# A change to a kernel

A Trainium2 kernel in Tile. Each change is traced through the code before it is run; then its result is given, and at the end why.

## The inputs

From the reference program:

~~~python
D_MODEL = 1024
BATCH = 1
SEQ = 256
DEPTH = 2
GRID_W = 64
CTX_LEN = 256
HEAD_DIM = 64
BLK = 128
WINDOW = 128
ROPE_THETA = 10000.0
EPS = 1e-6
NEG = -1e30
N_HEADS_A = 8
N_KV_A = 2
GROUP_A = N_HEADS_A // N_KV_A
N_HEADS_B = 8
N_KV_B = 2
GROUP_B = N_HEADS_B // N_KV_B
QA_W = N_HEADS_A * HEAD_DIM
KVA_W = N_KV_A * HEAD_DIM
QB_W = N_HEADS_B * HEAD_DIM
KVB_W = N_KV_B * HEAD_DIM
IN_AB = QA_W + 2 * KVA_W + QB_W + 2 * KVB_W
AB_SPLITS = (QA_W, QA_W + KVA_W, QA_W + 2 * KVA_W, QA_W + 2 * KVA_W + QB_W, QA_W + 2 * KVA_W + QB_W + KVB_W)
MIX_AB = QA_W + QB_W
N_HEADS_C = 8
DV_C = 2 * HEAD_DIM
IN_C = 3 * N_HEADS_C * DV_C
MIX_C = N_HEADS_C * DV_C
N_GROUPS = 4
EXPERTS_PER_GROUP = 8
N_EXPERTS = N_GROUPS * EXPERTS_PER_GROUP
TOP_K = 2
D_EXPERT = 512
N_EVEN = (DEPTH + 1) // 2
N_ODD = DEPTH // 2
NSA_HEADS = 8
NSA_KV_GROUPS = 2
NSA_HEAD_DIM = 64
NSA_BRANCHES = 3
CMP_BLOCK = 32
CMP_STRIDE = 16
CMP_HIDDEN = 256
SEL_BLOCK = 64
N_SELECT = 16
N_LOCAL = 2
MLA_HEADS = 8
def setup_inputs(seed=0):
    out = dict(first_inputs(seed))
    for name, value in second_inputs(seed + 1).items():
        if name != "x":
            out[name + "_2"] = value
    return out
def setup_inputs(seed=0):
    import zlib
    import numpy as np
    out = dict(_drawn_inputs(seed))
    spreads = {}
    factors = {'norm_mix': 3.235,
     'qn_a': 8.0,
     'kn_a': 8.0,
     'sink_a': 8.0,
     'qn_b': 8.0,
     'kn_b': 8.0,
     'qn_c': 6.568,
     'kn_c': 6.87,
     'lam_c': 2.722,
     'b_group': 5.61,
     'b_expert': 8.0,
     'cmp_pos_k_2': 7.8,
     'mla_q_norm_2': 8.0,
     'mla_kv_norm_2': 3.194,
     'nsa_out_norm_2': 4.353,
     'mla_out_norm_2': 4.192,
     'mlp_norm_2': 2.843}
    for name, (base, spread) in spreads.items():
        noise = np.random.default_rng([zlib.crc32(name.encode()), seed]).standard_normal(out[name].shape)
        drawn = base * np.exp(spread * noise) if base else spread * noise
        out[name] = __import__('jax').numpy.asarray(drawn.astype(out[name].dtype))
    for name, factor in factors.items():
        out[name] = (out[name] * factor).astype(out[name].dtype)
    return out
~~~

## The kernel

This version passes the check below. Parts that the changes do not touch are left out, as marked.

~~~python
import math
from contextlib import ExitStack
import numpy as np
import concourse.bass as bass
import concourse.tile as tile
from concourse import mybir
F32 = mybir.dt.float32
F32R = mybir.dt.float32r
BF = mybir.dt.bfloat16
I32 = mybir.dt.int32
AF = mybir.ActivationFunctionType
ALU = mybir.AluOpType
# ... lines 13 to 15 left out
P = 128
D = 1024
KT = D // P
EPS = 1e-6
NEG = -1e30
def shape_constants():
    f = np.float32
    p = np.arange(P)
    cols, off = [], {}
# ... lines 25 to 45 left out
    off["kept"] = (0, sum(c.shape[1] for c in cols))
# ... lines 47 to 59 left out
    return np.ascontiguousarray(np.concatenate(cols, 1)), off
CONST, COFF = shape_constants()
HOW = ["av ap", "f", "av ap", "f"]
PHOW = "av ap"
OHOW = "av"
FILL0 = ["av ap"]*8
FILL1 = ["av ap"]*5
FILL2 = ["av ap"]*3
def merge(*streams):
    live = [[0, n, g] for g, n in streams if n]
    while live:
        s = min(live, key=lambda x: (x[0] + 0.5) / x[1])
        s[0] += 1
        try:
# ... lines 74 to 80 stand in the diff
        self.tc, self.nc, self.I, self.out, self.ctx = tc, tc.nc, I, out, ctx
        self.n = 0
        self.pro = []
        self.slots()
    def pool(self, name, bufs=1, space=None, ctx=None):
        kw = {} if space is DRAM else {"reuse_waits": "tile"}
        if space is not None:
            kw["space"] = space
        return (ctx or self.ctx).enter_context(self.tc.tile_pool(name=name, bufs=bufs, **kw))
    def t(self, pool, shape, dt=F32, tag=None, bufs=None):
        self.n += 1
        kw = {} if bufs is None else {"bufs": bufs}
        return pool.tile(list(shape), dt, tag=tag or f"u{self.n}", name=f"{tag or 'u'}_{self.n}", **kw)
    def setup(self, tmp):
        nc, I = self.nc, self.I
# ... lines 96 to 98 left out
        more = self.t(tmp, [P, CONST.shape[1] - o3])
# ... lines 100 to 104 left out
        nc.scalar.dma_start(out=more, in_=I["const"][:, o3:])
# ... lines 106 to 108 left out
        self.x = [self.t(self.cp, [P, D]) for _ in range(4)]
# ... lines 110 to 112 left out
        self.ident = self.c("ident")
# ... lines 114 to 121 left out
        more = {nm: more[:, COFF[nm][0] - o3:COFF[nm][0] - o3 + P] for nm in ("causal", "anti", "tri")}
# ... lines 123 to 143 left out
        nc, I = self.nc, self.I
# ... lines 145 to 153 left out
        self.ring = self.pool("ring")
# ... lines 155 to 159 left out
    def setup2(self):
        nc, I = self.nc, self.I
# ... lines 162 to 175 left out
        nc.tensor.transpose(tp[:, :64], rows[:64, 0, :], self.ident[:64, :64])
# ... lines 177 to 181 left out
    def psum(self, ctx, **bufs):
        self.n += 1
        self.ps, self.pb = self.pool(f"ps{self.n}", space=PSUM, ctx=ctx), bufs
# ... lines 185 to 189 left out
    def table(self, pool, *names):
        o = COFF[names[0]][0]
        t = self.t(pool, [P, COFF[names[-1]][0] + COFF[names[-1]][1] - o])
        self.nc.sync.dma_start(out=t, in_=self.I["const"][:, o:o + t.shape[1]])
        return [t[:, COFF[n][0] - o:COFF[n][0] - o + COFF[n][1]].rearrange("p (t d) -> p t d", t=2) for n in names]
    BASE = {"raw": 4, "wh": 4, "wl": 4}
    def slots(self, pool=None, raw=0, wh=0, wl=0):
        self.xpool, self.more, self.turn = pool, {"raw": raw, "wh": wh, "wl": wl}, {}
    def slot(self, kind, dt=F32R):
        if kind == "raw" and self.pro:
            return self.pro.pop(0)
        base, more = self.BASE[kind], self.more[kind]
        i = self.turn[kind] = (self.turn.get(kind, -1) + 1) % (base + more)
# ... lines 203 to 209 stand in the diff
        out, how = [], (how or "").split()
        for n, k0 in enumerate(range(0, nk, g)):
            k = min(g, nk - k0)
            raw = self.slot("raw", F32)[:, :k * cols]
            nc.sync.dma_start(out=raw.rearrange("p (k f) -> p k f", k=k),
                              in_=ap[k0 * P:(k0 + k) * P, :].rearrange("(k p) f -> p k f", p=P))
            if not how:
# ... lines 217 to 223 stand in the diff
                nc.vector.tensor_copy(wh, raw)
            (nc.vector if lo == "v" else nc.gpsimd).tensor_tensor(out=wl, in0=raw, in1=wh.bitcast(F32), op=ALU.subtract)
            for i in range(k):
                c = slice(i * cols, (i + 1) * cols)
                out.append((wh[:, c], wl[:, c]))
        return out
    def w1(self, tag, bufs=2, dt=F32):
        return self.t(self.wk, [P, 256], dt, tag=tag, bufs=bufs)
    def w2(self, dt=F32, tag="w2", bufs=None):
        return self.t(self.wk, [P, 512], dt, tag=tag, bufs=bufs or self.n2)
    def split(self, hi, lo, src, psum=False):
        self.nc.scalar.activation(hi, src, AF.Copy)
        self.nc.vector.tensor_tensor(out=lo, in0=src, in1=hi.bitcast(F32), op=ALU.subtract)
    def mm3(self, o, xh, xl, wh, wl, start, stop):
        mm = self.nc.tensor.matmul
        mm(o, xh, wh, start=start, stop=False)
        mm(o, xh, wl, start=False, stop=False)
        mm(o, xl, wh, start=False, stop=stop)
# ... lines 242 to 252 left out
    def mod_chunk(self, l, n, how="av", tags=("f", "f")):
# ... lines 254 to 300 left out
    def row_rstd(self, xt, tag="junk"):
        nc = self.nc
        junk = self.w2(tag=tag, bufs=1).bitcast(BF)
        ssq = self.t(self.sm, [P, 1], tag="ssq", bufs=4)
        nc.scalar.activation(junk, xt, AF.Square, accum_out=ssq)
# ... lines 306 to 309 left out
        for xt in xs:
# ... lines 311 to 349 left out
    def norm_split(self, xs, A, B, pool, tag=None):
        h, lo = ([self.t(pool, [P, 2, 256], F32R, tag=tag, bufs=16 if tag else None) for _ in range(4)] for _ in range(2))
# ... lines 352 to 357 left out
    def mixer_ab(self):
        nc, I = self.nc, self.I
        es = ExitStack()
        self.sm = self.pool(f"sm{self.n}", ctx=es)
        self.psum(es, s=3, tp=2, o=1, pa=1, f=1)
# ... lines 363 to 369 left out
        oT = [[self.t(ap, [P, 4, 256], tag="oT", bufs=4) for _ in range(2)] for _ in range(2)]
# ... lines 371 to 384 left out
        self.wk, self.n2 = self.pool("abn", ctx=e2), 2
# ... lines 386 to 392 left out
        self.wk = self.pool("abq", ctx=e2)
        ak=ap; wo=self.wk
        QT, KTT, VT, scq = {}, {}, {}, {}
        w1 = lambda: self.t(self.wk, [P, 256], tag="w1", bufs=6)
        def sumsq(ps, nh, tag):
            sq = w1()[:, :nh * 64].rearrange("p (h d) -> p h d", h=nh)
# ... lines 399 to 402 left out
        def rope_gain(ps, nh, gi, tt):
# ... lines 404 to 407 left out
            t1 = w1()[:, :nh * 64].rearrange("p (h d) -> p h d", h=nh)
# ... lines 409 to 416 left out
        def qproc(ps, ab, g, tt):
# ... lines 418 to 421 left out
            hl = self.w2(F32R, "hl").rearrange("p (h d) -> p h d", h=4)
# ... lines 423 to 431 left out
        def kvproc(ps, ab, tt):
# ... lines 433 to 435 left out
            hl = self.w2(F32R, "hl").rearrange("p (h v d) -> p h v d", h=2, v=4)
# ... lines 437 to 454 left out
        def project(ab, tag):
            for j in range(3):
                c0 = 768 * ab + (512, 0, 256)[j]
                ws = self.weights(w_in[:, c0:c0 + 256], PHOW)
                for tt in range(4):
                    acc = self.P(tag)[:, 0:256]
                    h, lo = hT[tt // 2]
# ... lines 462 to 470 left out
        def attend(ab, units):
            ktT, vt = KTT[ab], VT[ab]
            for g, tt in units:
                k0, nk = (0, 4) if tt < 2 else (2, 2)
                qt, sc = QT[ab, g, tt], scq[ab, g, tt]
                who = tt // 2
                for hp in range(2):
# ... lines 478 to 501 left out
                    pr = [self.w2(tag="pr", bufs=4)[:, :nk * P] for _ in range(2)]
# ... lines 503 to 542 left out
        hl = {}
# ... lines 544 to 549 left out
        def output(who):
            gates = parts(who)
            oh, ol = hl[who]
            for n in range(2):
                ws = self.weights(w_out[:, n * 512:n * 512 + 512], OHOW)
                for i in range(2):
                    acc = self.P("s")
                    for k in range(KT):
                        self.mm3(acc, oh[k // 2][:, k % 2, i * P:(i + 1) * P], ol[k // 2][:, k % 2, i * P:(i + 1) * P],
                                 *ws[k], k == 0, k == KT - 1)
                    cs = slice(n * 512, n * 512 + 512)
                    t_ = self.w2(tag="hl")
                    nc.vector.tensor_tensor(out=t_, in0=acc, in1=gates[n], op=ALU.mult)
                    xt = self.x[2 * who + i]
                    nc.gpsimd.tensor_tensor(out=xt[:, cs], in0=xt[:, cs], in1=t_, op=ALU.add)
                    yield
# ... lines 566 to 569 left out
    def mixer_c(self):
        nc, I = self.nc, self.I
        lam_init = 0.8 - 0.6 * math.exp(-0.3)
        es = ExitStack()
        self.sm = self.pool(f"sm{self.n}", ctx=es)
        ap = self.pool("mc", ctx=es)
        self.psum(es, mm=2, tp=2, o=2)
        en = ExitStack()
        self.wk, self.n2 = self.pool("mcn", ctx=en), 2
        V = nc.vector
# ... lines 580 to 589 left out
        V.tensor_tensor(out=lp, in0=lamv[:, 0:4:2, :], in1=lamv[:, 1:4:2, :], op=ALU.mult)
        ls = self.t(ap, [P, 2])
        V.tensor_reduce(out=ls, in_=lp, axis=AX.X, op=ALU.add)
        nc.scalar.activation(ls, ls, AF.Exp)
        nlam = self.t(ap, [P, 1])
        V.tensor_tensor(out=nlam, in0=ls[:, 1:2], in1=ls[:, 0:1], op=ALU.subtract)
# ... lines 596 to 610 left out
        en = ExitStack()
        self.wk = wk = self.pool("mcw", ctx=en)
        oTh = self.t(ap, [P, KT, 256], F32R)
        oTl = self.t(ap, [P, KT, 256], F32R)
        def qk(ps, gi, tt, hl):
            sq = self.t(wk, [P, 4, 64], tag="w1", bufs=3)
# ... lines 617 to 623 left out
            else:
                t1 = self.t(wk, [P, 4, 64], tag="w1", bufs=3)
# ... lines 626 to 642 left out
        Q = {}
        def project(qi):
            kT = self.t(ap, [P, 4, 512], F32R, tag="kT", bufs=2)
            vt = self.t(ap, [P, 4, 2, 256], F32R, tag="vt", bufs=2)
            qT, sc = [], []
# ... lines 648 to 677 left out
        def attend(qi):
            qT, sc, kT, vt = Q.pop(qi)
            for tt in range(2):
                os = self.t(wk, [P, 2, P], tag="os", bufs=2)
                for j in range(2):
# ... lines 683 to 691 left out
                    pr = [self.w2(tag="pr", bufs=4) for _ in range(2)]
# ... lines 693 to 710 left out
                sq = self.t(wk, [P, 2, P], tag="w1", bufs=3)
# ... lines 712 to 728 left out
        self.wk = self.pool("mco", ctx=es)
        gate = self.gate_row(1, 2, 0, self.slot("raw", F32))
        self.out_proj(I["w_out_c"][0], oTh, oTl, gate)
        es.close()
    def out_proj(self, w, oh, ol, gate):
        nc = self.nc
        for n in range(2):
# ... lines 736 to 738 left out
            for i in range(2):
                for k in range(KT):
                    self.mm3(acc[:, i, :], oh[:, k, i * P:(i + 1) * P], ol[:, k, i * P:(i + 1) * P], *ws[k], k == 0, k == KT - 1)
                xt = self.x[i]
# ... lines 743 to 748 left out
    def moe(self, l, whos):
        nc, I, tc = self.nc, self.I, self.tc
        es = ExitStack()
        self.sm = self.pool(f"sm{self.n}", ctx=es)
        self.wk = wk = self.pool("moew", ctx=es)
        hTs = {who: self.t(wk, [P, 2, KT, P], tag="xp", bufs=2) for who in reversed(whos)}
        xs = [self.t(wk, [P, 512], tag=tag, bufs=2) for tag in ("hs", "ys") for _ in range(2)]
        mp = self.pool("moe", ctx=es)
        self.psum(es, mm=2, tp=3, o=1)
        NT = 2 * len(whos)
# ... lines 759 to 761 left out
        hh = [self.t(mp, [P, NT, D], F32R) for _ in range(2)]
        new_acc = lambda: [self.t(mp, [P, D], tag="acc", bufs=NT) for _ in range(NT)]
        pl = self.P("o")[:, :NT * 36].rearrange("p (t f) -> p t f", t=NT)
# ... lines 765 to 775 left out
        V, tt_, ts_, stt = nc.vector, nc.vector.tensor_tensor, nc.vector.tensor_scalar, nc.vector.scalar_tensor_tensor
        def red(x, op, shape=()):
# ... lines 778 to 819 left out
        oh = [first(de)]
        de2 = st(8, tag="d8", bufs=2)
        stt(de2, oh[0], NEG, de, op0=ALU.mult, op1=ALU.add)
# ... lines 823 to 834 left out
        pc = self.P("o")[:, :NT * 32].rearrange("p (t f) -> p t f", t=NT)
# ... lines 836 to 924 left out
        V.tensor_reduce(out=cmax, in_=cnt, axis=AX.X, op=ALU.max)
# ... lines 926 to 929 left out
        def up(e, xp, j):
            H = self.P("mm").rearrange("p (a b) -> p a b", a=2)
            hTp = self.P("o")
            for b, nm in enumerate(("w1", "w3")):
# ... lines 934 to 936 left out
                hs = self.t(wk, [P, 512], tag="hs", bufs=2)
# ... lines 938 to 960 left out
        def flush():
            for t in range(NT):
                xt = self.x[2 * whos[t // 2] + t % 2]
# ... lines 964 to 967 left out
        def scatter(yo, tk, w, mode):
# ... lines 969 to 971 left out
            for n in range(2):
# ... lines 973 to 976 left out
                for t in range(NT):
# ... lines 978 to 984 left out
                    else:
                        u = self.t(wk, [P, 512], tag="hs", bufs=2)
                        xt = self.x[2 * whos[t // 2] + t % 2]
# ... lines 988 to 991 left out
        more, self.more = self.more, dict.fromkeys(self.more, 0)
# ... lines 993 to 998 left out
        self.more = more
# ... lines 1000 to 1027 left out
    def overflow(self, l, NT, cnt, E, pos, vals, gather, lists, scatter, up, down):
        nc, tc = self.nc, self.tc
        V = nc.vector
        T = NT * P
        NB = 2 * T // 64
        es = ExitStack()
# ... lines 1034 to 1038 left out
        more = m0.rearrange("p a b -> p (a b)").rearrange("p (e n) -> p e n", e=32)
# ... lines 1040 to 1043 left out
        V.tensor_reduce(out=nb, in_=more, axis=AX.X, op=ALU.add)
# ... lines 1045 to 1061 left out
        V.tensor_reduce(out=el, in_=m1, axis=AX.X, op=ALU.add)
# ... lines 1063 to 1067 left out
        V.tensor_reduce(out=bl, in_=m1, axis=AX.X, op=ALU.add)
# ... lines 1069 to 1080 left out
        with tc.For_i(0, n, 1) as i:
# ... lines 1082 to 1086 left out
            for j in range(NT):
                g2 = [self.t(op, [P, 64], BF, tag="osel", bufs=2) for _ in range(2)]
# ... lines 1089 to 1097 left out
        es.close()
    def half_sum(self, dst, o, wk, n):
        nc = self.nc
        w = n * len(dst)
        tmp = self.t(wk, [64, 256], tag="otmp", bufs=2)[:, :w]
        nc.scalar.activation(tmp, o[64:P, :w], AF.Copy)
        for j, d in enumerate(dst):
            nc.vector.tensor_tensor(out=d, in0=o[0:64, j * n:(j + 1) * n], in1=tmp[:, j * n:(j + 1) * n], op=ALU.add)
# ... lines 1106 to 1108 left out
    def b2_attn(self, l):
        nc, I = self.nc, self.I
        V = nc.vector
        mm = nc.tensor.matmul
        es = ExitStack()
        self.sm = self.pool(f"sm{self.n}", ctx=es)
        ap = self.pool(f"b2{l}", ctx=es)
# ... lines 1116 to 1139 stand in the diff
                                in1=b[:, None, x * d // 2:(x + 1) * d // 2].to_broadcast([P, n, d // 2]), op=ALU.mult)
            nc.gpsimd.tensor_tensor(out=out, in0=out, in1=t1, op=ALU.add)
        w_in = I["w_in_2"][l]
        def project(c0, n, post):
            ws = self.weights(w_in[:, c0:c0 + n], B2H[0])
            for tt in range(2):
                acc = self.P("pa")[:, :n]
                for k in range(KT):
                    c = slice(tt * P, tt * P + P)
# ... lines 1149 to 1161 stand in the diff
                V.tensor_scalar(cn[:, a:b], acc[:, a:b], r, None, op0=ALU.mult)
            rope(kpe[:, tt:tt + 1, :], acc[:, None, 384:416], 1, r32a[:, tt], r32b[:, tt])
# ... lines 1164 to 1170 stand in the diff
            c = slice(tt * P, tt * P + P)
# ... lines 1172 to 1183 stand in the diff
                tp = self.P("tp")
                for j in range(4):
                    nc.tensor.transpose(tp[:96, j * P:(j + 1) * P], src[:, j, :].bitcast(F32), self.ident)
# ... lines 1187 to 1194 stand in the diff
                    acc = self.P("o")[:, :384]
                    n = slice(hg * 384, hg * 384 + 384)
# ... lines 1197 to 1203 stand in the diff
                    yield
                    acc = self.P("o")
# ... lines 1206 to 1212 stand in the diff
                    vv = mv[hg][:, tt]
# ... lines 1214 to 1229 stand in the diff
            nc.gpsimd.tensor_copy(hl[:, :, 2], hl[:, :, 1].bitcast(F32))
            tp = self.P("tp")
            for kv in range(2):
                for v in range(2):
                    nc.tensor.transpose(tp[:, (2 * v + kv) * P:(2 * v + kv + 1) * P],
                                        hl[:, kv, 2 * v:2 * v + 2, :].rearrange("p a b -> p (a b)").bitcast(F32), self.ident)
            nc.scalar.activation(kT[:, :, :, tt, b, :], tp.rearrange("p (v k t) -> p v k t", v=2, k=2), AF.Copy)
            o = vt[:, tt, b]
            nc.scalar.activation(o[:, :, 0:64], ps[:, 2:4], AF.Copy)
            V.tensor_tensor(out=o[:, :, 64:P], in0=ps[:, 2:4], in1=o[:, :, 0:64].bitcast(F32), op=ALU.subtract)
        def post_cs(acc, tt):
            ps = acc.rearrange("p (h d) -> p h d", d=64)
            rope(ctok[:, tt, 0], ps[:, 0:2], 2, r64a[:, tt], r64b[:, tt])
            nc.scalar.activation(ctok[:, tt, 1], ps[:, 2:4], AF.Copy)
            kv_branch(0, ps[:, 4:8], tt)
            tp = self.P("tp")
            for i in range(2):
                for kv in range(2):
                    nc.tensor.transpose(tp[:64, (2 * i + kv) * P:(2 * i + kv + 1) * P], ctok[:, tt, i, kv], self.ident)
            src = tp[:64].rearrange("p (i k t) -> p i k t", i=2, k=2)
            nc.scalar.activation(cT[0:64, :, :, tt * P:(tt + 1) * P], src, AF.Copy)
            if tt == 0:
                nc.scalar.activation(cT[64:P, :, :, 0:P - 1], src[:, :, :, 1:P], AF.Copy)
            else:
                nc.scalar.activation(cT[64:P, :, :, P - 1:2 * P - 1], src, AF.Copy)
        def post_wg(acc, tt):
# ... lines 1256 to 1264 stand in the diff
                tp = self.P("tp")
# ... lines 1266 to 1279 stand in the diff
                    for a in range(2):
                        V.tensor_tensor(out=xf[:, kv, 8 * a:8 * a + 8, :], in0=src[:, 0:16:2, a:a + 15],
                                        in1=pos[:, 8 * a:8 * a + 8, None].to_broadcast([P, 8, 15]), op=ALU.add)
                    oh = xt[:, :, kv * 32:kv * 32 + 15]
                    nc.scalar.activation(oh, xf[:, kv], AF.Copy)
                    V.tensor_tensor(out=xt[:, :, 64 + kv * 32:64 + kv * 32 + 15], in0=xf[:, kv], in1=oh.bitcast(F32),
# ... lines 1286 to 1288 left out
                w1 = I["cmp_w1_k_2" if i == 0 else "cmp_w1_v_2"][l]
                for q in range(4):
                    for k, (wh, wl) in enumerate(self.weights(w1[q * 512:q * 512 + 512, :], B2H[1])):
                        k += 4 * q
# ... lines 1293 to 1312 stand in the diff
                        V.tensor_tensor(out=hl[:, v], in0=kc, in1=hl[:, 0].bitcast(F32), op=ALU.subtract)
                    tp = self.P("tp")
                    for v in range(2):
                        nc.tensor.transpose(tp[:, v * 64:v * 64 + 64],
                                            hl[:, 2 * v:2 * v + 2, :].rearrange("p a b -> p (a b)").bitcast(F32), self.ident[:64, :64])
                    nc.scalar.activation(kcT.rearrange("p v k n -> p (v k n)"), tp[:, 0:128], AF.Copy)
                else:
# ... lines 1320 to 1322 left out
                               start=(f == 0), stop=(f == 1))
                    ocv = oc[:16, 0:128].rearrange("p (k d) -> p k d", k=2)
                    nc.scalar.activation(vc[:, :, 0:64], ocv, AF.Copy)
# ... lines 1326 to 1336 stand in the diff
                for tt in range(2):
                    nk = tt + 1
                    s2 = self.P("s").rearrange("p (a b) -> p a b", a=2)
                    c = slice(tt * P, tt * P + P)
                    for i, j in enumerate(js):
                        for n, (a, b) in enumerate(((0, 0), (0, 1), (1, 0))):
                            mm(s2[:, i, 0:nk * P], mq[hg][:96, a, j, c], mk[hg][:96, b, j, 0:nk * P], start=(n == 0), stop=False)
                        mm(s2[:, i, c], self.identb, self.causb, start=False, stop=True)
                    m = self.t(self.sm, [P, 2], tag="mm4", bufs=3)
# ... lines 1346 to 1352 stand in the diff
                    V.reciprocal(ssum, ssum)
                    nc.gpsimd.tensor_tensor(out=pr[:, :, 0:nk * P], in0=pr[:, :, 0:nk * P],
                                            in1=ssum[:, :, None].to_broadcast([P, 2, nk * P]), op=ALU.mult)
                    prs.append(pr)
                    yield
                for i, j in enumerate(js):
                    hh = 4 * hg + j
# ... lines 1360 to 1366 stand in the diff
                    for k in range(2):
                        c = slice(k * P, 256)
# ... lines 1369 to 1375 stand in the diff
            tc_ = slice(tt * P, tt * P + P)
            sc = self.P("o")[:, 0:128].rearrange("p (h n) -> p h n", h=8)
            for hh in range(8):
                for v in range(2):
                    mm(sc[:, hh, :], qT[:, hh, tc_], kcT[:, v, hh // 4, 0:16], start=(v == 0), stop=False)
                mm(sc[:, hh, :], self.identb, self.cmpmb[:, tt, hh, :], start=False, stop=True)
# ... lines 1382 to 1388 stand in the diff
            V.tensor_reduce(out=sm8, in_=pc, axis=AX.X, op=ALU.add)
            V.tensor_scalar(sm8, sm8, 1e-30, None, op0=ALU.max)
            V.reciprocal(sm8, sm8)
            V.tensor_tensor(out=sm8, in0=sm8, in1=gate[:, tt, :, 0], op=ALU.mult)
            V.tensor_tensor(out=pc, in0=pc, in1=sm8[:, :, None].to_broadcast([P, 8, 16]), op=ALU.mult)
            yield
            for hp in range(4):
# ... lines 1396 to 1402 stand in the diff
                    for v in range(2):
                        mm(s, q, kT[:, v, kv, 0:nk].rearrange("p t b k -> p (t b k)"), start=(v == 0), stop=False)
                    mm(s[:, tt * 256:tt * 256 + 256], self.identb, self.causb2.rearrange("p a k -> p (a k)"), start=False, stop=True)
                    sv = s.rearrange("p (t b k) -> p b t k", t=nk, b=2)
                    if nk == 1:
# ... lines 1408 to 1411 left out
                    for b in range(2):
                        nc.scalar.activation(pr[:, j, b], sv[:, b], AF.Exp, bias=m[:, j, b:b + 1], scale=0.125,
                                             accum_out=ssum[:, j, b:b + 1])
                V.reciprocal(ssum, ssum)
                V.tensor_tensor(out=ssum, in0=ssum, in1=gate[:, tt, 2 * hp:2 * hp + 2, 1:3], op=ALU.mult)
# ... lines 1417 to 1424 stand in the diff
                        for j in range(2):
                            nc.tensor.transpose(tp[:, (2 * b + j) * P:(2 * b + j + 1) * P], pr[:, j, b, t, :], self.ident)
                    self.split(ph[:, t], pl_[:, t], tp)
# ... lines 1428 to 1435 stand in the diff
                    mm(o, vc[:, kv, :], src, start=(i == 0), stop=False)
                for t in range(nk):
                    for b in range(2):
# ... lines 1439 to 1452 stand in the diff
                mm(so[:, 0:1], sq[:, i, :], self.ones, start=(i == 0), stop=(i == 3))
# ... lines 1454 to 1460 stand in the diff
        def output(br):
# ... lines 1462 to 1469 stand in the diff
                xt = self.x[tt]
                for n in range(2):
                    cs = slice(n * 512, n * 512 + 512)
                    acc = self.P("pa")
                    for i in range(4):
                        k = 4 * br + i
                        self.mm3(acc, oh[0][:, k, c], ol[0][:, k, c], *ws[n][i], i == 0, i == 3)
                    V.scalar_tensor_tensor(xt[:, cs], acc, rs[br, tt], xt[:, cs], op0=ALU.mult, op1=ALU.add)
                    yield
        def chain(*gs):
# ... lines 1480 to 1490 stand in the diff
        V = nc.vector
        es = ExitStack()
        self.sm = self.pool(f"sm{self.n}", ctx=es)
        ap = self.pool(f"ff{l}", ctx=es)
        self.psum(es, mm=2, tp=2, o=2)
        wk = self.pool(f"ffw{l}", ctx=es)
        self.wk, self.n2 = wk, 4
        self.slots(ap, 8, 3, 3)
        h = self.t(ap, [P, KT, 256], F32R)
        lo = self.t(ap, [P, KT, 256], F32R)
        def sink_f(kk, f=None):
            if f is None:
                return self.t(wk, [P, 2, 256], tag="w2", bufs=self.n2)
            self.split(h[:, 2 * kk:2 * kk + 2, :], lo[:, 2 * kk:2 * kk + 2, :], f)
        r0 = self.c1["mlp_norm_2"] + 8 * l
        self.norm_T(self.x[0:2], [self.colB[:, r0 + k:r0 + k + 1] for k in range(KT)], None, sink_f)
        acc = [self.P("mm").rearrange("p (a b) -> p a b", a=2) for _ in range(2)]
        def ff1(fb):
            ws = self.weights(I["w_ff1_2"][l][:, fb * 512:fb * 512 + 512])
            a = [self.t(wk, [P, 4, 256], F32R, tag="ah", bufs=4) for _ in range(2)]
            for f2 in range(2):
                p1 = self.P("o").rearrange("p (a b) -> p a b", a=2)
                for j in range(2):
                    f = 2 * f2 + j
                    for k in range(KT):
                        wh, wl = ws[k]
# ... lines 1517 to 1540 left out
        for tt in range(2):
            xt = self.x[tt]
# ... lines 1543 to 1547 left out
    def final(self):
        nc = self.nc
        es = ExitStack()
        self.sm = self.pool(f"sm{self.n}", ctx=es)
        wk = self.pool("fin", ctx=es)
        self.wk, self.n2 = wk, 2
# ... lines 1554 to 1591 left out
~~~

## The check

Each version is built for the chip and then run in the instruction-level simulator with its race detector on. The run must end, and the outputs must be finite and agree with the reference within bounds. A version can fail by a data race, a semaphore race, a deadlock, NaN or inf, wrong values, a read of memory that it has not written, or a refusal by the build. The simulator fills memory that was never written with NaN and refuses most reads of bytes that still belong to an earlier tile. Tile gives a tile its slot at its first write; tiles of one tag take their slots in the order in which the code first writes them, while other ready work may be reordered; a deadlock over slots is found when the kernel is built.

## Change 1, to the kernel above

~~~diff
--- before.py
+++ after.py
@@ -74,7 +74,9 @@
             next(s[2])
         except StopIteration:
             live.remove(s)
-B2H = ["av ap", "av ap", "av ap"]
+B2H = ["av", "av ap", "av ap"]
+B2S = [(), (0, 2, 2), (0, 1, 1)]
+B2N = (3, 2)
 B2P = dict(s=3, tp=2, o=1, pa=2)
 class Kern:
     def __init__(self, tc, I, out, ctx):
@@ -203,7 +205,7 @@
         if i < base:
             return self.t(self.ring, [P, 1024], dt, tag=kind, bufs=base)
         return self.t(self.xpool, [P, 1024], dt, tag="x" + kind, bufs=more)
-    def weights(self, ap, how="av"):
+    def weights(self, ap, how="av", own=None):
         nc = self.nc
         nk, cols = ap.shape[0] // P, ap.shape[1]
         g = 1024 // cols
@@ -217,7 +219,7 @@
                 out += [(raw[:, i * cols:(i + 1) * cols], None) for i in range(k)]
                 continue
             hi, lo = how[n % len(how)]
-            wh, wl = (self.slot(w)[:, :k * cols] for w in ("wh", "wl"))
+            wh, wl = (self.t(own, [P, k * cols], F32R) if own else self.slot(w)[:, :k * cols] for w in ("wh", "wl"))
             if hi == "a":
                 nc.scalar.activation(wh, raw, AF.Copy)
             else:
@@ -1116,24 +1118,37 @@
         self.psum(es, **B2P)
         en = ExitStack()
         self.wk = self.pool(f"b2n{l}", ctx=en)
-        W = lambda n=4: self.t(wk, [P, 256 * n], tag=f"w{n}", bufs={1: 3, 2: 4, 4: 4}[n])
+        W = lambda kind, n, bufs=2: self.t(self.wk, [P, 256 * n], tag=kind, bufs=bufs)
         r64a, r64b, r32a, r32b = self.table(ap, "r64a", "r64b", "r32a", "r32b")
         w2c = self.t(ap, [P, 2, 2, 64])
         for i, nm in enumerate(("cmp_w2_k_2", "cmp_w2_v_2")):
             nc.sync.dma_start(out=w2c[:, i], in_=I[nm][l].rearrange("(k p) f -> p k f", p=P))
         c1 = lambda nm, n: [self.colB[:, self.c1[nm] + n * l + k:self.c1[nm] + n * l + k + 1] for k in range(n)]
-        h = self.t(ap, [P, KT, 256], F32R, tag="b8", bufs=8)
-        lo = self.t(ap, [P, KT, 256], F32R, tag="b8", bufs=8)
+        h, lo = (self.t(ap, [P, KT, 256], F32R, tag="b8", bufs=8) for _ in range(2))
         def sink_f(kk, f=None):
             if f is None:
                 return self.w2(tag="nf", bufs=2).rearrange("p (k t) -> p k t", k=2)
             self.split(h[:, 2 * kk:2 * kk + 2, :], lo[:, 2 * kk:2 * kk + 2, :], f)
         self.norm_T(self.x[0:2], c1("attn_norm_2", 8), None, sink_f)
         en.close()
-        self.wk = wk = self.pool(f"b2w{l}", ctx=es)
+        def phase(*more):
+            en.close()
+            self.wk = self.pool(f"b2w{self.n}", ctx=en)
+            self.slots(self.wk, *more)
+        b8 = lambda *shape: self.t(ap, [P] + list(shape), F32R, tag="b8", bufs=8)
+        mq, mk = [b8(2, 4, 256) for _ in range(2)], [b8(2, 4, 256) for _ in range(2)]
+        mv = [self.t(ap, [P, 2, 4, P], F32R, tag="mv", bufs=2) for _ in range(2)]
+        qT = b8(8, 256)
+        kT = b8(2, 2, 2, 2, P)
+        vt = self.t(ap, [P, 2, 2, 2, P], F32R)
+        gate = self.t(ap, [P, 2, 8, 3])
+        cT = self.t(ap, [P, 2, 2, 256])
+        kcT = self.t(ap, [P, 2, 2, 32], F32R)
+        vc = self.t(ap, [16, 2, P], F32R)
+        phase(*B2S[0])
         def rope(out, ps, n, a, b):
             d = a.shape[-1]
-            t1 = W(2)[:, :n * d].rearrange("p (n d) -> p n d", n=n)
+            t1 = W("t1", 2)[:, :n * d].rearrange("p (n d) -> p n d", n=n)
             V.tensor_tensor(out=t1, in0=ps, in1=a[:, None, :].to_broadcast([P, n, d]), op=ALU.mult)
             for x in range(2):
                 V.tensor_tensor(out=out[:, :, x * d // 2:(x + 1) * d // 2], in0=ps[:, :, (1 - x) * d // 2:(2 - x) * d // 2],
@@ -1149,13 +1164,14 @@
                     self.mm3(acc, h[:, k, c], lo[:, k, c], *ws[k], k == 0, k == KT - 1)
                 post(acc, tt)
                 yield
-        cqT = [self.t(ap, [P, 2, 256], F32R, tag="b2", bufs=4) for _ in range(2)]
-        ckT = [self.t(ap, [P, 256], F32R) for _ in range(2)]
-        kpe = self.t(ap, [P, 2, 32])
+        cqT = [self.t(self.wk, [P, 2, 256], F32R) for _ in range(2)]
+        ckT = [self.t(self.wk, [P, 256], F32R) for _ in range(2)]
+        kpe = self.t(self.wk, [P, 2, 32])
+        ctok = self.t(self.wk, [P, 2, 2, 2, 64])
         def post_lat(acc, tt):
-            cn = W(2)
+            cn = W("q", 2)
             for i, (a, b) in enumerate(((0, 256), (256, 384))):
-                junk = W(1)
+                junk = W("w1", 1)
                 ssq = self.t(self.sm, [P, 1], tag="ssq", bufs=4)
                 nc.scalar.activation(junk[:, :b - a], acc[:, a:b], AF.Square, accum_out=ssq)
                 r = self.rstd_from(ssq, 1, b - a, "rs")
@@ -1164,7 +1180,7 @@
             tp = self.P("tp")
             for j in range(3):
                 nc.tensor.transpose(tp[:, j * P:(j + 1) * P], cn[:, j * P:(j + 1) * P], self.ident)
-            f = W(2)
+            f = W("q", 2)
             gc = c1("mla_q_norm_2", 2) + c1("mla_kv_norm_2", 1)
             for j in range(3):
                 V.tensor_scalar(f[:, j * P:(j + 1) * P], tp[:, j * P:(j + 1) * P], gc[j], None, op0=ALU.mult)
@@ -1172,12 +1188,9 @@
             self.split(cqT[0][:, :, c], cqT[1][:, :, c], f[:, 0:256].rearrange("p (k t) -> p k t", k=2))
             self.split(ckT[0][:, c], ckT[1][:, c], f[:, 256:384])
         merge((project(1304, 416, post_lat), 2))
-        mq = [self.t(ap, [P, 2, 4, 256], F32R, tag="b8", bufs=8) for _ in range(2)]
-        mk = [self.t(ap, [P, 2, 4, 256], F32R, tag="b8", bufs=8) for _ in range(2)]
-        mv = [self.t(ap, [P, 2, 4, P], F32R, tag="mv", bufs=2) for _ in range(2)]
         def heads96(f, dst, tt):
-            hi = W(2)[:, 0:384].rearrange("p (h d) -> p h d", h=4).bitcast(F32R)
-            lo_ = W(2)[:, 0:384].rearrange("p (h d) -> p h d", h=4).bitcast(F32R)
+            hi = self.t(self.wk, [P, 384], tag="hi", bufs=1).rearrange("p (h d) -> p h d", h=4).bitcast(F32R)
+            lo_ = self.t(self.wk, [P, 384], tag="lo", bufs=1).rearrange("p (h d) -> p h d", h=4).bitcast(F32R)
             nc.scalar.activation(hi, f, AF.Copy)
             nc.gpsimd.tensor_tensor(out=lo_, in0=f, in1=hi.bitcast(F32), op=ALU.subtract)
             for i, src in enumerate((hi, lo_)):
@@ -1187,8 +1200,8 @@
                 nc.scalar.activation(dst[:96, i, :, tt * P:(tt + 1) * P],
                                      tp[:96].rearrange("p (h t) -> p h t", h=4), AF.Copy)
         def ups():
-            wq = self.weights(I["w_q_up_2"][l], "av")
-            wkv = self.weights(I["w_kv_up_2"][l], "av")[0]
+            wq = self.weights(I["w_q_up_2"][l], "av", self.wk)
+            wkv = self.weights(I["w_kv_up_2"][l], "av", self.wk)[0]
             for hg in range(2):
                 for tt in range(2):
                     c = slice(tt * P, tt * P + P)
@@ -1197,7 +1210,7 @@
                     for k in range(2):
                         self.mm3(acc, cqT[0][:, k, c], cqT[1][:, k, c], wq[k][0][:, n], wq[k][1][:, n], k == 0, k == 1)
                     av = acc.rearrange("p (h d) -> p h d", h=4)
-                    f = W(2)[:, 0:384].rearrange("p (h d) -> p h d", h=4)
+                    f = self.t(self.wk, [P, 4, 96], tag="f", bufs=1)
                     nc.scalar.activation(f[:, :, 0:64], av[:, :, 0:64], AF.Copy)
                     rope(f[:, :, 64:96], av[:, :, 64:96], 4, r32a[:, tt], r32b[:, tt])
                     heads96(f, mq[hg], tt)
@@ -1206,7 +1219,7 @@
                     n = slice(hg * 512, hg * 512 + 512)
                     self.mm3(acc, ckT[0][:, c], ckT[1][:, c], wkv[0][:, n], wkv[1][:, n], True, True)
                     av = acc.rearrange("p (h d) -> p h d", h=4)
-                    f = W(2)[:, 0:384].rearrange("p (h d) -> p h d", h=4)
+                    f = self.t(self.wk, [P, 4, 96], tag="f", bufs=1)
                     nc.scalar.activation(f[:, :, 0:64], av[:, :, 0:64], AF.Copy)
                     nc.gpsimd.tensor_copy(f[:, :, 64:96], kpe[:, tt, None, :].to_broadcast([P, 4, 32]))
                     heads96(f, mk[hg], tt)
@@ -1214,16 +1227,10 @@
                     nc.scalar.activation(vv[:, :, 0:64], av[:, :, 64:P], AF.Copy)
                     V.tensor_tensor(out=vv[:, :, 64:P], in0=av[:, :, 64:P], in1=vv[:, :, 0:64].bitcast(F32), op=ALU.subtract)
                     yield
-        qT = self.t(ap, [P, 8, 256], F32R, tag="b8", bufs=8)
-        kT = self.t(ap, [P, 2, 2, 2, 2, P], F32R, tag="b8", bufs=8)
-        vt = self.t(ap, [P, 2, 2, 2, P], F32R, tag="vt")
-        gate = self.t(ap, [P, 2, 8, 3])
-        cT = self.t(ap, [P, 2, 2, 256])
-        ctok = self.t(ap, [P, 2, 2, 2, 64], tag="b2", bufs=4)
         def kv_branch(b, ps, tt):
-            k = W(1)[:, 0:128].rearrange("p (h d) -> p h d", h=2)
+            k = W("w1", 1)[:, 0:128].rearrange("p (h d) -> p h d", h=2)
             rope(k, ps[:, 0:2], 2, r64a[:, tt], r64b[:, tt])
-            hl = W(2).rearrange("p (h v d) -> p h v d", h=2, v=4).bitcast(F32R)
+            hl = W("q", 2).rearrange("p (h v d) -> p h v d", h=2, v=4).bitcast(F32R)
             nc.scalar.activation(hl[:, :, 0], k, AF.Copy)
             nc.scalar.activation(hl[:, :, 3], k, AF.Copy)
             nc.gpsimd.tensor_tensor(out=hl[:, :, 1], in0=k, in1=hl[:, :, 0].bitcast(F32), op=ALU.subtract)
@@ -1256,9 +1263,9 @@
             kv_branch(1, acc[:, 0:256].rearrange("p (h d) -> p h d", d=64), tt)
             nc.scalar.activation(gate[:, tt].rearrange("p h b -> p (h b)"), acc[:, 256:280], AF.Sigmoid)
         def post_q(acc, tt):
-            q = W(2).rearrange("p (h d) -> p h d", h=8)
+            q = W("q", 2).rearrange("p (h d) -> p h d", h=8)
             rope(q, acc.rearrange("p (h d) -> p h d", h=8), 8, r64a[:, tt], r64b[:, tt])
-            hl = W(4).rearrange("p (h d) -> p h d", h=8).bitcast(F32R)
+            hl = W("hl", 4, 1).rearrange("p (h d) -> p h d", h=8).bitcast(F32R)
             nc.scalar.activation(hl[:, :, 0:64], q, AF.Copy)
             nc.gpsimd.tensor_tensor(out=hl[:, :, 64:P], in0=q, in1=hl[:, :, 0:64].bitcast(F32), op=ALU.subtract)
             for b in range(2):
@@ -1266,14 +1273,12 @@
                 for j in range(4):
                     nc.tensor.transpose(tp[:, j * P:(j + 1) * P], hl[:, 4 * b + j, :].bitcast(F32), self.ident)
                 nc.scalar.activation(qT[:, 4 * b:4 * b + 4, tt * P:(tt + 1) * P], tp.rearrange("p (h t) -> p h t", h=4), AF.Copy)
-        kcT = self.t(ap, [P, 2, 2, 32], F32R)
-        vc = self.t(ap, [16, 2, P], F32R)
         def compress():
             for i in range(2):
-                xt = self.t(ap, [P, 16, P], F32R, tag="b8", bufs=8)
+                xt = b8(16, P)
                 V.tensor_scalar(xt.rearrange("p a b -> p (a b)"), self.c("ident")[:, 0:1].to_broadcast([P, 2048]), 0.0, None,
                                 op0=ALU.mult)
-                xf = W(2)[:, 0:480].rearrange("p (k j n) -> p k j n", k=2, j=16)
+                xf = W("xf", 2, 1)[:, 0:480].rearrange("p (k j n) -> p k j n", k=2, j=16)
                 for kv in range(2):
                     src = cT[:, i, kv, :].rearrange("p (n s) -> p s n", s=16)
                     pos = self.posT[:, i, l, :]
@@ -1293,20 +1298,20 @@
                         mm(hc, xt[:, k, :], wh, start=(k == 0), stop=False)
                         mm(hc, xt[:, k, :], wl, start=False, stop=(k == 15))
                     yield
-                hs = W(1)
+                hs = W("w1", 1)
                 nc.scalar.activation(hs, hc, AF.Copy)
                 ht = self.P("pa")
                 for f in range(2):
                     mm(ht[:, f * 64:f * 64 + 64], hs[:, f * P:(f + 1) * P], self.c("ii"), start=True, stop=True)
-                g = W(1)[:, 0:128].rearrange("p (f r) -> p f r", f=2)
+                g = W("w1", 1)[:, 0:128].rearrange("p (f r) -> p f r", f=2)
                 nc.scalar.activation(g.rearrange("p f r -> p (f r)"), ht[:, 0:128], AF.Silu)
                 oc = self.P("pa")
                 if i == 0:
                     for f in range(2):
                         mm(oc[:64, 0:64], g[:, f, :], w2c[:, 0, f, :], start=(f == 0), stop=(f == 1))
-                    kc = W(1)[:64, 0:64]
+                    kc = W("w1", 1)[:64, 0:64]
                     nc.scalar.activation(kc, oc[:64, 0:64], AF.Copy)
-                    hl = W(1)[:64].rearrange("p (v d) -> p v d", v=4).bitcast(F32R)
+                    hl = W("w1", 1)[:64].rearrange("p (v d) -> p v d", v=4).bitcast(F32R)
                     for v in (0, 3):
                         nc.scalar.activation(hl[:, v], kc, AF.Copy)
                     for v in (1, 2):
@@ -1326,11 +1331,9 @@
                     V.tensor_tensor(out=vc[:, :, 64:P], in0=ocv, in1=vc[:, :, 0:64].bitcast(F32), op=ALU.subtract)
                 yield
         oT = [self.x[2].rearrange("p (k t) -> p k t", k=4), self.x[3].rearrange("p (k t) -> p k t", k=4)]
-        pts = [self.t(ap, [P, 2, 256], F32R, tag=f"mp{j}") for j in range(2)]
-        for j in range(2):
-            V.tensor_scalar(pts[j][:, 1, 0:P], self.ident, 0.0, None, op0=ALU.mult)
         sc96 = 96.0 ** -0.5
         def latent():
+            pts = [self.t(self.wk, [P, 2, 256], F32R, tag="pt", bufs=4) for _ in range(4)]
             for hp in range(4):
                 hg, js = hp // 2, (2 * (hp % 2), 2 * (hp % 2) + 1)
                 prs = []
@@ -1346,7 +1349,7 @@
                     V.tensor_reduce(out=m, in_=s2[:, :, 0:nk * P], axis=AX.X, op=ALU.max)
                     V.tensor_scalar(m, m, -sc96, None, op0=ALU.mult)
                     ssum = self.t(self.sm, [P, 2], tag="ms4", bufs=3)
-                    pr = W(2).rearrange("p (h k) -> p h k", h=2)
+                    pr = W("pr", 2, 4).rearrange("p (h k) -> p h k", h=2)
                     for i in range(2):
                         nc.scalar.activation(pr[:, i, 0:nk * P], s2[:, i, 0:nk * P], AF.Exp, bias=m[:, i:i + 1], scale=sc96,
                                              accum_out=ssum[:, i:i + 1])
@@ -1360,7 +1363,7 @@
                     tp = self.P("tp")
                     for b, (tt, k) in enumerate(((0, 0), (1, 0), (1, 1))):
                         nc.tensor.transpose(tp[:, b * P:(b + 1) * P], prs[tt][:, i, k * P:(k + 1) * P], self.ident)
-                    ph, pl_ = pts
+                    ph, pl_ = pts[2 * i:2 * i + 2]
                     self.split(ph[:, 0, :], pl_[:, 0, :], tp[:, 0:256])
                     self.split(ph[:, 1, P:256], pl_[:, 1, P:256], tp[:, 256:384])
                     o = self.P("o")
@@ -1369,7 +1372,7 @@
                         mm(o[:, c], mv[hg][:, k, j, :], ph[:, k, c], start=(k == 0), stop=False)
                         mm(o[:, c], mv[hg][:, k, j, :], pl_[:, k, c], start=False, stop=(k == 1))
                     r0 = 64 * (hh % 2)
-                    self.half_sum([oT[1][r0:r0 + 64, hh // 2, :]], o, wk, 256)
+                    self.half_sum([oT[1][r0:r0 + 64, hh // 2, :]], o, self.wk, 256)
                     yield
         def nsa(tt):
             nk = tt + 1
@@ -1382,7 +1385,7 @@
             mc = self.t(self.sm, [P, 8], tag="mc8", bufs=2)
             V.tensor_reduce(out=mc, in_=sc, axis=AX.X, op=ALU.max)
             V.tensor_scalar(mc, mc, -1e20, None, op0=ALU.max)
-            pc = self.t(wk, [P, 8, 16], tag="pc", bufs=2)
+            pc = self.t(self.wk, [P, 8, 16], tag="pc", bufs=2)
             V.tensor_tensor(out=pc, in0=sc, in1=mc[:, :, None].to_broadcast([P, 8, 16]), op=ALU.subtract)
             nc.scalar.activation(pc, pc, AF.Exp, scale=0.125)
             sm8 = self.t(self.sm, [P, 8], tag="sm8", bufs=2)
@@ -1396,7 +1399,7 @@
                 kv = hp // 2
                 m = self.t(self.sm, [P, 2, 2], tag="m22", bufs=3)
                 ssum = self.t(self.sm, [P, 2, 2], tag="s22", bufs=3)
-                pr = W(4)[:, 0:nk * 512].rearrange("p (h t b k) -> p h b t k", h=2, t=nk, b=2)
+                pr = W("pr", 4, B2N[0])[:, 0:nk * 512].rearrange("p (h t b k) -> p h b t k", h=2, t=nk, b=2)
                 for j in range(2):
                     s = self.P("s")[:, 0:nk * 256]
                     q = qT[:, 2 * hp + j, tc_]
@@ -1417,8 +1420,8 @@
                 for j in range(2):
                     for b in range(2):
                         (V if b else nc.gpsimd).tensor_scalar(pr[:, j, b], pr[:, j, b], ssum[:, j, b:b + 1], None, op0=ALU.mult)
-                ph = W(4).rearrange("p (t x) -> p t x", t=2).bitcast(F32R)
-                pl_ = W(4).rearrange("p (t x) -> p t x", t=2).bitcast(F32R)
+                ph = W("ph", 4, B2N[1]).rearrange("p (t x) -> p t x", t=2).bitcast(F32R)
+                pl_ = W("pl", 4, B2N[1]).rearrange("p (t x) -> p t x", t=2).bitcast(F32R)
                 for t in range(nk):
                     tp = self.P("tp")
                     for b in range(2):
@@ -1428,8 +1431,8 @@
                 tp = self.P("tp")
                 for j in range(2):
                     nc.tensor.transpose(tp[:16, j * P:(j + 1) * P], pc[:, 2 * hp + j, :], self.ident)
-                ch = self.t(wk, [16, 256], F32R, tag="ch", bufs=1)
-                cl = self.t(wk, [16, 256], F32R, tag="cl", bufs=1)
+                ch = self.t(self.wk, [16, 256], F32R, tag="ch", bufs=2)
+                cl = self.t(self.wk, [16, 256], F32R, tag="cl", bufs=2)
                 self.split(ch, cl, tp[:16, 0:256])
                 o = self.P("o")[:, 0:256]
                 for i, src in enumerate((ch, cl)):
@@ -1439,14 +1442,14 @@
                         st = vt[:, t, b, kv, :]
                         mm(o, st, ph[:, t, b * 256:b * 256 + 256], start=False, stop=False)
                         mm(o, st, pl_[:, t, b * 256:b * 256 + 256], start=False, stop=(t == nk - 1 and b == 1))
-                self.half_sum([oT[0][64 * j:64 * j + 64, hp, tc_] for j in range(2)], o, wk, P)
+                self.half_sum([oT[0][64 * j:64 * j + 64, hp, tc_] for j in range(2)], o, self.wk, P)
                 yield
         oh, ol = [], []
         gains = c1("nsa_out_norm_2", 4) + c1("mla_out_norm_2", 4)
         rs = {}
         def parts(br, tt):
             c = slice(tt * P, tt * P + P)
-            sq = W(2).rearrange("p (a b) -> p a b", a=4)
+            sq = W("sq", 2, 1).rearrange("p (a b) -> p a b", a=4)
             nc.scalar.activation(sq, oT[br][:, :, c], AF.Square)
             so = self.P("o")
             for i in range(4):
@@ -1454,7 +1457,7 @@
             ss = self.t(self.sm, [P, 1], tag="ssq", bufs=4)
             V.tensor_copy(ss, so[:, 0:1])
             rs[br, tt] = self.rstd_from(ss, 1, 512, "rs")
-            f = W(2).rearrange("p (a b) -> p a b", a=4)
+            f = W("f", 2, 1).rearrange("p (a b) -> p a b", a=4)
             for i in range(4):
                 (V if i % 2 else nc.gpsimd).tensor_scalar(f[:, i, :], oT[br][:, i, c], gains[4 * br + i], None, op0=ALU.mult)
             self.split(oh[0][:, 4 * br:4 * br + 4, c], ol[0][:, 4 * br:4 * br + 4, c], f)
@@ -1462,8 +1465,8 @@
             w = I["w_out_2"][l]
             ws = [self.weights(w[br * 512:br * 512 + 512, n * 512:n * 512 + 512], B2H[2]) for n in range(2)]
             if not oh:
-                oh.append(self.t(ap, [P, KT, 256], F32R, tag="b8", bufs=8))
-                ol.append(self.t(ap, [P, KT, 256], F32R, tag="b8", bufs=8))
+                oh.append(b8(KT, 256))
+                ol.append(b8(KT, 256))
             for tt in range(2):
                 parts(br, tt)
                 c = slice(tt * P, tt * P + P)
@@ -1480,11 +1483,15 @@
             for g in gs:
                 yield from g
         merge((chain(project(0, 512, post_q), project(1024, 280, post_wg), project(512, 512, post_cs)), 6),
-              (chain(ups()), 8))
+              (ups(), 8))
+        phase(*B2S[1])
         merge((latent(), 16), (compress(), 12))
-        merge((nsa(0), 5), (chain(output(1)), 4))
+        phase(*B2S[2])
+        merge((nsa(0), 5), (output(1), 4))
         merge((nsa(1), 5))
         merge((output(0), 4))
+        en.close()
+        self.slots()
         es.close()
     def b2_ff(self, l):
         nc, I = self.nc, self.I
~~~

### Trace

1. The diff, hunk by hunk.
- `B2H[0]` becomes "av"; new `B2S` (extra raw/wh/wl slots per phase) and `B2N = (3, 2)`.
- `weights` gains `own`: `wh`, `wl` become untagged tiles of the given pool.
- `W` now takes `kind, n, bufs` and allocates in `self.wk` with `tag=kind`. New `phase` closes `en`, opens a new work pool and calls `self.slots`. `mq, mk, mv, qT, kT, vt, gate, cT, kcT, vc` move up; `vt` loses its tag.
- `rope` uses tag "t1"; `cqT, ckT, kpe, ctok` move from `ap` to the phase-0 pool.
- `post_lat`: tags "q" (2 slots), "w1" (2 slots).
- `heads96`: tags "hi", "lo", one slot each; `ups` owns its weights, `f` tag "f", one slot.
- `kv_branch`, `post_q`: tags "w1", "q", "hl" (1 slot).
- `compress`: "xf" (1 slot), "w1" (2 slots, was 3).
- `pts` becomes four tiles of tag "pt" inside `latent`; the zeroing of `pts[j][:, 1, 0:P]` is removed; "pr" with 4 slots.
- `nsa`: "pr" 3 slots of 1024, "ph", "pl" 2 each, "ch", "cl" 2 each.
- `parts`: "sq", "f" one slot each; `oh, ol` through `b8`.
- Driver: `phase` between merges, final `en.close()` and `self.slots()`.

2. `phase` mechanics. `en.close()` on an already closed ExitStack does nothing, and the stack accepts new contexts. `phase(*())` gives `self.slots(self.wk)` with all extras 0. Are pool names unique? `b2w{self.n}` uses a counter that grows with every tile, so they are. `ap` tiles (`xt`, `oh`, `ol`) are created while a later pool is open; `b8` existed as a tag in `ap` before, with the same 8 KiB size.

3. Do phase-0 tiles outlive their pool? `cqT, ckT, kpe` are last read in `ups`; `ctok` only in `post_cs`. Both end in the first large merge. Readers in later phases take `cT, kcT, vc, vt, kT, qT, gate, mq, mk, mv`, all in `ap`. `rope` is called only in phase 0. The generators read `self.wk` when they run, after the matching `phase`. `prs` and `pts` die inside `latent`, `pc` inside `nsa`. No tile crosses a close.

4. Removed zeroing. Is `ph[:, 1, 0:P]` read? `for k in range(2): c = slice(k * P, 256)` gives k=0: `ph[:, 0, 0:256]`, written by the first `split`; k=1: `ph[:, 1, 128:256]`, written by the second. The unzeroed quarter is never read. `pts[2*i:2*i+2]` gives tiles 0,1 for i=0 and 2,3 for i=1: four tiles in four slots, rewritten in place for hp=1..3, with Tile tracking those dependencies. No wait that matters leaves with the removed block.

5. Tag "b8", 8 slots. Tiles: h, lo, mq[0], mk[0], mq[1], mk[1], qT, kT make 8 in phase 0. The two `xt` take the slots of h and lo, which are free after the last `project`. `oh`, `ol` are first written in `output(1)`, after `compress` and `latent` have released `xt`, `mq`, `mk`. Slots come at first write, so moving the `tile()` calls changes nothing.

6. Tag "q", 2 slots. `post_lat`: `cn` (A), `f` (B); next tt, `cn` waits on the transposes of A, `f` on the splits of B. Both come earlier in program order. `post_q`: `q` is read into `hl` ("hl"), then free. `kv_branch`: one `hl` at a time, freed by its transposes. `ups` no longer uses the tag. At most two are live.

7. Tag "w1", 2 slots, phase 0: two `junk` per tt with no reader, `k` read by three ops inside `kv_branch`. Phase 1, i=0: `hs` (A), `g` (B), `kc` waits for `hs`, whose readers are the `ht` matmuls, earlier. `hl` waits for `g`, whose readers are the `oc` matmuls, earlier. `kc` and `hl` are then both live: two slots suffice. i=1: `hs` follows `kc`; `g` follows `hl`, read by transposes earlier. The i=1 readers of `g` lie in left-out lines 1320 to 1322. No cycle forms.

8. One-slot tags in `ups`. q half: `f` is written by ScalarE and `rope`, then read by `activation(hi, f)` and the GpSimd subtract before the `yield`. `hi`, `lo_` are read by transposes in the same `heads96`. The next `f` waits only on earlier readers. `rope` takes "t1" and frees it at the GpSimd add before returning, so both streams share two slots safely. `f` is a contiguous [P, 4, 96] tile, as the earlier view was. GpSimd operands `f`, `hi`, `kpe` are SBUF.

9. Owned weights. `w_q_up_2` has 768 columns, so g=1, two tiles of [P, 768] per half; `w_kv_up_2` gives [P, 1024]. With these off the ring, `project` alone uses wh/wl: 512 columns give g=2, nk=8, four slots, equal to `BASE`; 416 columns also four; 280 columns give g=3, three. Each next `project` waits on matmuls of the previous one. With "av", `wl` is a VectorE `tensor_tensor` of two SBUF inputs from partition 0, the same quadrant. Could that VectorE wait block a reader? The matmuls that free the slot precede it in program order.

10. Slot rotation in phases 1 and 2. Phase 1: wh cycles over 4+2; `compress` loads [512, 256] with g=4, one slot per q. "xwh" has `bufs=2`; raw has no extras, so "xraw" is never created. Phase 2: cycle of 5. `output(1)` takes n=0: turns 0,1; n=1: turns 2,3, four live in the ring. `output(0)`: turn 4 ("xwh", `bufs=1`), then 0,1,2, released by `output(1)`. The final `self.slots()` drops the closed pool.

11. Tags "pr", "ph", "pl". Phase 1: "pr" is [P, 512], two live per hp out of 4. Phase 2 is a new pool with "pr" [P, 1024] ×3, so sizes and `bufs` do not clash; "f" is likewise [P, 384] in phase 0 and [P, 512] in phase 2. In `nsa`, `pr`, `ph`, `pl_` each hold their own tag. `sq` and `f` are consumed within `parts`.

12. SBUF per partition, work pool, KiB. Before: w1 3, w2 8, w4 16, pc 1, ch/cl 2, otmp 2 = 32, plus in `ap` b2 8, ckT 2, kpe 0.25, pts 4 = 46.25. After, phase 0: t1 4, q 4, w1 2, hl 4, hi/lo 3, f 1.5, cqT 4, ckT 2, kpe 0.25, ctok 2, wq 12, wkv 8 = 46.75. Phase 1: xwh 8, xwl 8, pt 8, pr 8, xf 2, w1 2, otmp 2 = 38. Phase 2: xwh 4, xwl 4, pr 12, ph 8, pl 8, ch/cl 4, pc 1, otmp 2, sq 2, f 2 = 47. The peak grows by about 768 bytes. The absolute total cannot be formed, since tiles of the constant pool are left out. PSUM tags and `B2P` are unchanged.

13. Weighing. No certain fault turned up: every reduced tag frees on earlier readers, no tile crosses a pool close, and numerics are unchanged. The residual risks are a build refusal over the sub-KiB growth, then ordering when a new phase pool reuses freed bytes, which `reuse_waits="tile"` in `pool` covers. The riskiest new access is the read of the unzeroed `pts`, closed by `c = slice(k * P, 256)`. The forecast is a pass.

Verdict before the run: it passes the check (chance of passing: 77 in 100).

### Result

The version passed the check.

## Why change 1 passed

A near version deadlocked:

~~~text
DeadlockException: Deadlock detected!
Tile xwh_5966_22073 (needed by I-22075, InstActivation from kernel.py::224) is waiting for a slot of tag 'xwh' of pool 'b2w5895' (bufs=2); all of that tag's slots are held by xwh_5941_22007, xwh_5944_22013.
Tile o_6007_22287 (needed by I-22288, InstMatmult from kernel.py::241) is waiting for a slot of tag 'o' of pool 'ps5858' (bufs=1); all of that tag's slots are held by o_5986_22194.
Tile wh_6035_22420 (needed by I-22422, InstActivation from kernel.py::224) is waiting for a slot of tag 'wh' of pool 'ring' (bufs=4); all of that tag's slots are held by wh_5947_22019, wh_5997_22232, wh_6000_22238, wh_6032_22414.
[cut]
~~~

From that version to this one (the hunks that bear on the fault; 3 others are left out):

~~~diff
--- before.py
+++ after.py
@@ -76,5 +76,5 @@
             live.remove(s)
 B2H = ["av", "av ap", "av ap"]
-B2S = [(0, 2, 2), (0, 2, 2), (0, 1, 1)]
+B2S = [(), (0, 2, 2), (0, 1, 1)]
 B2N = (3, 2)
 B2P = dict(s=3, tp=2, o=1, pa=2)
@@ -206,5 +206,5 @@
             return self.t(self.ring, [P, 1024], dt, tag=kind, bufs=base)
         return self.t(self.xpool, [P, 1024], dt, tag="x" + kind, bufs=more)
-    def weights(self, ap, how="av"):
+    def weights(self, ap, how="av", own=None):
         nc = self.nc
         nk, cols = ap.shape[0] // P, ap.shape[1]
@@ -220,5 +220,5 @@
                 continue
             hi, lo = how[n % len(how)]
-            wh, wl = (self.slot(w)[:, :k * cols] for w in ("wh", "wl"))
+            wh, wl = (self.t(own, [P, k * cols], F32R) if own else self.slot(w)[:, :k * cols] for w in ("wh", "wl"))
             if hi == "a":
                 nc.scalar.activation(wh, raw, AF.Copy)
@@ -1201,6 +1201,6 @@
                                      tp[:96].rearrange("p (h t) -> p h t", h=4), AF.Copy)
         def ups():
-            wq = self.weights(I["w_q_up_2"][l], "av")
-            wkv = self.weights(I["w_kv_up_2"][l], "av")[0]
+            wq = self.weights(I["w_q_up_2"][l], "av", self.wk)
+            wkv = self.weights(I["w_kv_up_2"][l], "av", self.wk)[0]
             for hg in range(2):
                 for tt in range(2):
~~~

The weak place is the merge of the `project` chain with `ups()`, because `wq` stays live until the `hg = 1` matmuls. The line that holds it is `self.t(own, ...) if own else self.slot(w)`, called with `self.wk`. It keeps `wq` and `wkv` out of the rotating tags. With `B2S[0] = ()`, each `project` then needs at most four of the four ring slots.

In the near version `(0, 2, 2)` gave a cycle of six. `project(1304, 416)` took turns 0–3. `wq` took turns 4 and 5, both `xwh` slots (likely `xwh_5941`, `xwh_5944`), and `wkv` took turn 0 (likely `wh_5947`). `project(0, 512)` took turns 1–3, then turn 4: `xwh_5966` waits for `wq`. The last `wq` readers need `o` (bufs=1), held by `o_5986`. Its `rope` likely queues on "t1" behind `post_q`, which needs `xwh_5966`. The message is cut there.

The rule comes from the check and the message: a tile waits for a free slot of its own tag, and tiles of one tag are first written in code order.

The starting kernel also shared slots. It likely kept one ring slot free beside the three that `ups` held, with `pa=2`; its extras are not printed. Either edit alone: not run. The simulator pass settles nothing about the chip.

The trace in hindsight. The forecast was right. Step 9 decided it: with the weights owned, `project` alone needs 4, 4, 3 and 4 slots against a `BASE` of 4. It did not say that sharing would deadlock, and step 13 ranked the unzeroed `pts` read as riskiest instead of the long-lived `wq`. Step 12's sums recount as 46.25, 46.75, 38 and 47 KiB; the result settles that the space fits. Step 7 rested on left-out readers of `g`. Steps 9 and 10 inferred weight shapes from slices and constants. Step 13 guessed what `reuse_waits="tile"` covers; the pass settles that for the simulator only.

To carry over. When interleaved streams draw weights from one rotation spread over two tags, run the turn counter by hand. Check that tiles living across many yields do not fill a whole tag that the other stream needs before their last reader.
